# A change to a kernel

A Trainium2 kernel in raw Bass. Each change is traced through the code before it is run; then its result is given, and at the end why.

## The inputs

From the reference program:

~~~python
D_MODEL = 2048
BATCH = 1
SEQ = 256
DEPTH = 1
CHUNK = 64
Q_BLOCK = 128
ROPE_THETA = 10000.0
EPS = 1e-6
MIX_WIDTH = D_MODEL
HEAD_DIM = 128
A_WIDTH = MIX_WIDTH // 2
B_WIDTH = MIX_WIDTH - A_WIDTH
A_HEADS = A_WIDTH // HEAD_DIM
B_HEADS = B_WIDTH // HEAD_DIM
IDX_HEADS = 16
IDX_DIM = 64
TOPK_MAX = 256
SPLITS = (A_WIDTH, A_WIDTH, A_WIDTH, A_WIDTH, IDX_HEADS * IDX_DIM, IDX_DIM, IDX_HEADS,
          B_WIDTH, B_WIDTH, B_WIDTH, B_WIDTH)
N_IN = sum(SPLITS)
GRID_W = 64
N_Q_HEADS = 8
N_KV_HEADS = 2
Q_PER_KV = N_Q_HEADS // N_KV_HEADS
ATTN_W = N_Q_HEADS * HEAD_DIM
KV_W = N_KV_HEADS * HEAD_DIM
HYENA_W = D_MODEL - ATTN_W
HYENA_GROUPS = 8
HYENA_ORDER = 2
SHORT_TAPS = 3
FILTER_EMB = 33
FILTER_HIDDEN = 64
DECAY_TARGET = 1e-2
FAST_DECAY_PCT = 0.3
SLOW_DECAY_PCT = 1.5
IN_W = (HYENA_ORDER + 1) * HYENA_W + ATTN_W + 2 * KV_W + 2 * D_MODEL
D_FF = -(-8 * D_MODEL // (3 * 256)) * 256
_drawn_inputs = setup_inputs
def setup_inputs(seed=0):
    out = dict(first_inputs(seed))
    for name, value in second_inputs(seed + 1).items():
        if name != "x":
            out[name + "_2"] = value
    return out
def setup_inputs(seed=0):
    import zlib
    import numpy as np
    out = dict(_drawn_inputs(seed))
    spreads = {}
    factors = {'ada_b': 3.035,
     'norm_g': 7.099,
     'q_norm_g': 8.0,
     'k_norm_g': 8.0,
     'idx_k_norm_g': 8.0,
     'hgrn_lb_logits': 8.0,
     'hgrn_norm_g': 26.101,
     'b_gate_2': 64.0,
     'hy_conv_b_2': 51.432,
     'flt_b1_2': 64.0,
     'flt_b2_2': 64.0,
     'flt_b3_2': 64.0,
     'flt_freq_2': 64.0,
     'q_norm_g_2': 46.018,
     'k_norm_g_2': 37.933,
     'mix_norm_g_2': 3.631,
     'flt_w1_2': 8.0,
     'flt_w2_2': 8.0,
     'flt_w3_2': 8.0,
     'flt_w4_2': 8.0,
     'ffn_norm_g_2': 8.0}
    for name, (base, spread) in spreads.items():
        noise = np.random.default_rng([zlib.crc32(name.encode()), seed]).standard_normal(out[name].shape)
        drawn = base * np.exp(spread * noise) if base else spread * noise
        out[name] = jnp.asarray(drawn.astype(out[name].dtype))
    for name, factor in factors.items():
        out[name] = (out[name] * factor).astype(out[name].dtype)
    return out
~~~

## The kernel

This version passes the check below. Parts that the changes do not touch are left out, as marked.

~~~python
import math
from contextlib import ExitStack
import numpy as np
import concourse.bass as bass
from concourse import mybir
from concourse.alu_op_type import AluOpType as ALU
F32 = mybir.dt.float32
F32R = mybir.dt.float32r
I32 = mybir.dt.int32
ACT = mybir.ActivationFunctionType
AX = mybir.AxisListType
P = 128
SEQ = 256
TT = SEQ // P
D = 2048
KT = D // P
HD = 128
CHUNK = 64
EPS = 1e-6
A_W = 1024
NH = A_W // HD
IDX_H, IDX_D = 16, 64
TOPK = min(256, SEQ // 4)
A_Q, A_K, A_V, A_G, I_Q = (i * A_W for i in range(5))
I_K = 5 * A_W
I_W = I_K + IDX_D
R_Q = I_W + IDX_H
R_F, R_I, R_G = R_Q + A_W, R_Q + 2 * A_W, R_Q + 3 * A_W
N_IN = R_G + A_W
# ... lines 30 to 37 left out
EMB, HID = 33, 64
FK = 3
GW = 512
CK = 4
RING = 4
HT = 2
PARTS = CK // HT
HRING = 4
# ... lines 46 to 51 stand in the diff
PI_1, PI_2, PI_3 = 3.140625, 9.67502593994140625e-4, 1.509957990978376432e-7
ROUND = 12582912.0
# ... lines 54 to 57 left out
C_NORM, C_MIX, C_FFN, C_CW, C_CB, C_HB, C_AB = 0, KT, 2 * KT, 3 * KT, P, P + 24, P + 32
GROUPS_IN = ([(R_F + GW * q, GW) for q in range(2)] + [(R_Q + GW * q, GW) for q in range(2)]
             + [(R_I + GW * q, GW) for q in range(2)] + [(I_K, IDX_D + IDX_H)]
# ... lines 61 to 69 stand in the diff
AT_AT = 123
MIX_AT = 145
LEAD = 3
LAYER_AFTER = (11, 12)
EMBED_AFTER = (0, 0, 2, 3, 5, 6, 7, 8, 10, 11, 12)
QK2_ROOT_GROUP = 15
class Gemm:
# ... lines 77 to 90 left out
    def part(self, j, n=0):
        return self.n0 + self.parts * j + n
    def end(self):
        return self.part(self.groups)
class Spare:
# ... lines 96 to 102 stand in the diff
                self.over = True
            elif isinstance(x, int):
                self.since = x
            else:
                self.left -= x
    def rest(self):
        for _ in self.work:
            pass
        self.over = True
def build(nc, a, out):
    Gemm.chunks = Gemm.groups_before = 0
    ctx = ExitStack()
    with ctx:
        def sem(name):
            return ctx.enter_context(nc.semaphore(name))
        def sb(name, shape, dt=F32, stack=ctx):
            return stack.enter_context(nc.sbuf_tensor(name, shape, dt))
# ... lines 120 to 129 left out
        ones = sb("ones", [P, P])
        cols = sb("cols", [P, 2 * P])
        mod_cols = sb("mod_cols", [P, 2 * KT])
        g_col = sb("g_col", [P, KT])
        c_col = sb("c_col", [P, KT])
        c_sig = sb("c_sig", [P, KT])
# ... lines 136 to 139 left out
        hs = sb("hs", [P, 2, 16])
        nm = sb("nm", [P, 16])
# ... lines 142 to 147 stand in the diff
        w23 = sb("w23", [P, 2, P])
        h3T = sb("h3T", [P, P])
# ... lines 150 to 154 left out
        sn_rope = sb("sn_rope", [P, 5, 2 * TT * 96], F32, st)
# ... lines 156 to 198 left out
        mod_row = sb("mod_row", [P, 2 * D], F32, st)
        mod_part = sb("mod_part", [P, 2, GW], F32, st)
# ... lines 201 to 218 left out
        raw = sb("raw", [P, RING, CK, GW], F32, st)
# ... lines 220 to 228 left out
        proj = sb("proj", [P, TT, N_IN], F32, st)
        trig = sb("trig", [P, 2, TT, 96], F32, st)
        gains = sb("gains", [P, 4, HD], F32, st)
        st.close()
        gate_raw = [proj[:, c, A_Q:A_Q + CK * GW].rearrange("p (k n) -> p k n", k=CK) for c in range(2)]
        lb, lb_tmp = proj[:, :, I_Q:I_Q + A_W], xtmp[:].rearrange("p a n -> p (a n)")
        kc = proj[:, :, R_F:R_F + A_W]
        lf = ka = proj[:, :, A_G:A_G + A_W]
        qa = proj[:, :, R_G:R_G + A_W]
# ... lines 238 to 247 left out
        hbuf = sb("hbuf", [P, TT, D], F32, st)
# ... lines 249 to 263 left out
        merged = proj2[:, :, 0:D]
# ... lines 265 to 270 stand in the diff
            return a[name].rearrange("a (c k p) n -> (a c) p k n", k=CK, p=P)
        g_in = Gemm([(w1v, 0)], KT, len(GROUPS_IN), GROUPS_IN)
        g_o = Gemm([(view("w_out"), 0)], KT, 4)
# ... lines 274 to 279 left out
        v_chain, a_chain = sem("v_chain"), sem("a_chain")
        landed = [sem(f"landed{i}") for i in range(RING)]
        ada_used = sem("ada_used")
        mod_parts = sem("mod_parts")
        gate_landed = [sem(f"gate_landed{i}") for i in range(2)]
        gate_used = sem("gate_used")
# ... lines 286 to 289 left out
        n_ada = N_ADA - ADA_GATE
# ... lines 291 to 297 left out
        def stream(sp, gm, beside=None):
# ... lines 299 to 326 left out
        def multiply_group(pe, gm, j, stat, before=None, beside=None):
# ... lines 328 to 349 left out
        def multiply(pe, gm, stat, before=None):
            for j in range(gm.groups):
                multiply_group(pe, gm, j, stat, before if j == 0 else None)
        filled = sem("filled")
        used = {"v": sem("used_v"), "a": sem("used_a")}
# ... lines 355 to 357 left out
        def bank(pe, key, reader):
            u = len(order)
            if u >= len(pm):
                r, n = order[u - len(pm)]
                pe.wait_ge(used[r], n)
            count[reader] += 1
            order.append((reader, count[reader]))
            assert key not in units, key
            units[key] = (u, reader, count[reader])
            return pm[u % len(pm)]
        def content(eng, key, reader=None):
            u, r, n = units[key]
            if reader is not None:
                assert r == reader and seen[r] == n - 1, (key, r, n, seen)
                seen[r] = n
            eng.wait_ge(filled, u + 1)
            return pm[u % len(pm)]
        signals = {}
        def sig(name):
            if name not in signals:
                signals[name] = sem(name)
            return signals[name]
        block = ctx.enter_context(nc.Block())
# ... lines 381 to 401 left out
        def _(pe):
            def mm(o, l, r, start=True, stop=True, **kw):
                return nc.tensor.matmul(o, l, r, start=start, stop=stop, **kw)
            def drained(key):
                _, r, n = units[key]
                pe.wait_ge(used[r], n)
# ... lines 408 to 417 left out
            def turning(parts):
                todo = [(name, src, u) for name, src, k_tiles in parts for u in range(k_tiles // 2)]
                for x in todo[:3]:
                    turn_unit(*x)
                def before(n):
                    if n + 3 < len(todo):
                        turn_unit(*todo[n + 3])
                    name, _, u = todo[n]
                    drained((name, u))
                return before
# ... lines 428 to 466 left out
            for key, t_, n in (("ra", rows_a, P), ("rb", rows_b, P)):
# ... lines 468 to 492 stand in the diff
                    for t in range(TT):
                        o = ((h % 2) * TT + t) * P
                        i = nc.tensor.transpose(b[:, o:o + P], src[:, t, h * HD:h * HD + HD], ident[:])
                i.then_inc(filled, 1)
# ... lines 497 to 557 left out
            def index():
# ... lines 559 to 568 left out
                for t in range(TT):
                    nk = P * (t + 1)
                    for j in range(IDX_H // 2):
# ... lines 572 to 578 left out
                        m.then_inc(filled, 1)
                pe.wait_ge(gate_used, RING * ADA_GATE + 2)
                for j in range(ADA_GATE):
                    yield INDEX_AT[2] + IDX_H // 2 + j
                    mm(bank(pe, ("gate", j), "v")[:, :], ones[:], gate[:, j * GW:j * GW + GW]).then_inc(filled, 1)
            def attend_beside():
                for x, (name, c0) in enumerate((("q", A_Q), ("k", A_K))):
                    for u in range(NH // 2):
                        yield QK_AT + 2 * x + u // 2
                        pe.wait_ge(sig("qk_roped"), x + 1)
                        turn_heads_unit(name, proj[:, :, c0:c0 + A_W], u, "a")
                drained(("k", NH // 2 - 1))
                n = len(AT_STEPS)
                for i in range(n + 6):
                    yield AT_AT + i
# ... lines 594 to 619 left out
            def block_one():
                yield from recurrence()
                yield from index()
                yield from attend_beside()
                for u in range(6):
# ... lines 625 to 631 stand in the diff
            def turn_mix_in(n):
                if n in (2, 3):
                    turn_mix(n + 4)
                drained(("mix", n))
# ... lines 636 to 737 left out
        def _(dve):
            v = nc.vector
            links = [0]
            def link(ins):
                links[0] += 1
                ins.then_inc(v_chain, 1)
                dve.wait_ge(v_chain, links[0])
            def drained(key):
                _, r, n = units[key]
                dve.wait_ge(used[r], n)
            def turned_by(key):
                dve.wait_ge(filled, units[key][0] + 1)
# ... lines 750 to 834 left out
            def normalise(name):
                dve.wait_ge(sig(name + "_sq"), 4 * TT)
                link(v.tensor_reduce(hs[:, 0, 0:TT], hs[:, 1, 0:4 * TT].rearrange("p (t a) -> p t a", a=4), AX.X, ALU.add))
                v.tensor_scalar(hs[:, 0, 0:TT], hs[:, 0, 0:TT], 1.0 / D, EPS, ALU.mult, ALU.add).then_inc(sig(name + "_ms"), 1)
                dve.wait_ge(sig(name + "_root"), 1)
                link(v.reciprocal(hs[:, 0, 0:TT], hs[:, 0, 0:TT]))
                for t in range(TT):
                    link(v.tensor_scalar(hbuf[:, t], x_res[:, t], hs[:, 0, t:t + 1], None, ALU.mult))
                dve.sem_inc(sig(name + "_rows"), 1)
            def head_scale(name, src, n, d):
                m = hs[:, 0:2, 0:n]
                dve.wait_ge(sig(name + "_sq"), 1)
                link(v.tensor_reduce(m, src.rearrange("p t (h d) -> p t h d", d=d), AX.X, ALU.add))
                v.tensor_scalar(m, m, 1.0 / d, EPS, ALU.mult, ALU.add).then_inc(sig(name + "_ms"), 1)
                dve.wait_ge(sig(name + "_root"), 1)
                link(v.reciprocal(m, m))
                return m
# ... lines 852 to 921 left out
            v.tensor_copy(cols[:, P:2 * P], content(dve, "rb", "v")[:, 0:P]).then_inc(used["v"], 1)
            v.tensor_copy(w1T[:, 0, 0:EMB], content(dve, "w1", "v")[:, 0:EMB]).then_inc(used["v"], 1)
            drained("w1")
            w_, wh_, wl_ = (w1T[:, q, 0:EMB] for q in range(3))
            link(v.tensor_scalar(wh_, w_, 4097.0, None, ALU.mult))
# ... lines 927 to 956 stand in the diff
            def gate_row():
# ... lines 958 to 964 stand in the diff
                        x = v.scalar_tensor_tensor(acc, gate_raw[i % 2][:, k], c_sig[:, CK * c + k:CK * c + k + 1], acc,
                                                   ALU.mult, ALU.add)
                        if k < CK - 1:
                            x.then_inc(sig("gate_step"), 1)
                            dve.wait_ge(sig("gate_step"), 3 * i + k + 1)
                        else:
# ... lines 971 to 996 stand in the diff
                    link(v.tensor_scalar(kc[:, t], kc[:, t], -1.0, 1.0, ALU.mult, ALU.add))
# ... lines 998 to 1010 left out
                for h in range(NH + 1):
                    if h < NH:
# ... lines 1013 to 1033 left out
                        dve.sem_inc(sig("a_ready"), 1)
                    if h >= 1:
                        yield HEAD_AT + 2 * h + 1 + LEAD
                        b = content(dve, ("oT", h - 1), "v")
                        v.tensor_copy(heads(proj, R_Q)[:, :, h - 1], b[:, 0:TT * HD].rearrange("p (t d) -> p t d", d=HD))\
# ... lines 1039 to 1056 stand in the diff
                for t in range(TT):
                    nk = P * (t + 1)
# ... lines 1059 to 1061 left out
                    for j in range(IDX_H // 2):
# ... lines 1063 to 1071 left out
                        n += 1
                        dve.wait_ge(sig("relu_used"), n)
# ... lines 1074 to 1088 stand in the diff
                n = len(AT_STEPS)
                for i in range(n + 6):
                    yield AT_AT + i + LEAD
# ... lines 1092 to 1102 left out
                    if i >= 6:
# ... lines 1104 to 1109 left out
                        v.scalar_tensor_tensor(heads(proj, A_Q)[:, t, h], b[:, 0:HD], rs[:, x:x + 1],
                                               heads(proj, A_G)[:, t, h], ALU.mult, ALU.mult).then_inc(used["v"], 1)
                        if x in (n // 2 - 1, n - 1):
                            drained(("at1", "o", x))
                            dve.sem_inc(sig("mix_a"), 1)
            def gate_recurrence(n):
# ... lines 1116 to 1131 stand in the diff
                    for q, x in enumerate((cos_q, sin_q)):
                        i = v.tensor_tensor(turns[:, w, q].rearrange("p t (a h) -> p t a h", a=2),
                                            x.unsqueeze(2).to_broadcast([P, TT, 2, HD // 2]), g, ALU.mult)
                        i.then_inc(v_chain, 1)
# ... lines 1136 to 1138 left out
            def rotate_gained(x, w, t):
                n = x.shape[-2]
                t1, t2 = (flat_tmp[:, q * GW:q * GW + n * HD].rearrange("p (n a h) -> p n a h", n=n, a=2) for q in range(2))
                for q, o in enumerate((t1, t2)):
                    i = v.tensor_tensor(o.rearrange("p n a h -> p n (a h)"), x,
                                        turns[:, w, q, t].unsqueeze(1).to_broadcast([P, n, HD]), ALU.mult)
                    i.then_inc(v_chain, 1)
                    links[0] += 1
                dve.wait_ge(v_chain, links[0])
                x4 = x.rearrange("p n (a h) -> p n a h", a=2)
                v.tensor_tensor(x4[:, :, 0], t1[:, :, 0], t2[:, :, 1], ALU.subtract).then_inc(v_chain, 1)
# ... lines 1150 to 1157 stand in the diff
                v.tensor_scalar(hn[:, 0:TT], hn[:, 0:TT], 1.0 / IDX_D, EPS, ALU.mult, ALU.add).then_inc(sig("ki_ms"), 1)
                link(v.tensor_scalar(iw[:], proj[:, :, I_W:I_W + IDX_H], IDX_H ** -0.5, None, ALU.mult))
# ... lines 1160 to 1177 left out
                for x, (c0, j0) in enumerate(((A_Q, IN_Q), (A_K, IN_K))):
# ... lines 1179 to 1188 left out
                    if x == 0:
                        link(v.tensor_scalar(m, m, HD ** -0.5, None, ALU.mult))
                        dve.sem_inc(sig("qk_roped"), 1)
# ... lines 1192 to 1205 stand in the diff
            for n in range(g_in.parts):
# ... lines 1207 to 1221 left out
            def residual(gm, name, gated):
                def step(j):
                    pair = multiplied(dve, gm, j)
                    o = slice(GW * j, GW * j + GW)
                    x = x_res[:, :, o]
                    if gated:
                        tmp = xtmp[:].rearrange("p (t a) n -> p t (a n)", t=TT)
                        v.tensor_tensor(tmp, pair[:], gate[:, o].unsqueeze(1).to_broadcast([P, TT, GW]), ALU.mult)\
                         .then_inc(evac[pair_of(gm, j)], 1)
                        evacuated(dve, gm, j)
                        v.tensor_tensor(x, x, tmp, ALU.add).then_inc(sig(name + "_added"), 1)
                        dve.wait_ge(sig(name + "_added"), j + 1)
                    else:
                        v.tensor_tensor(x, pair[:], x, ALU.add).then_inc(evac[pair_of(gm, j)], 1)
                return step
            def filter_sum(e):
                dve.wait_ge(sig("z_in"), 32 * (e + 1))
                p_, e_, s_, b_, d_, t_ = (f_tmp[:, q] for q in range(6))
                acc = h3T[:]
                for j in range(FK):
                    z_, zh, zl = (z_k[:, e % 2, q, j] for q in range(3))
                    w_, wh, wl = (w1T[:, q, e * FK + j:e * FK + j + 1] for q in range(3))
# ... lines 1244 to 1450 left out
        def _(act):
            s = nc.scalar
            links = [0]
            def link(ins):
                links[0] += 1
                ins.then_inc(a_chain, 1)
                act.wait_ge(a_chain, links[0])
            def turned_by(key):
                act.wait_ge(filled, units[key][0] + 1)
# ... lines 1460 to 1465 left out
            def root(name):
                act.wait_ge(sig(name + "_ms"), 1)
                s.activation(hs[:, 0, 0:TT], hs[:, 0, 0:TT], ACT.Sqrt).then_inc(sig(name + "_root"), 1)
# ... lines 1469 to 1492 left out
                def step(j):
                    pair = multiplied(act, gm, j)
                    o = c0 + GW * j
                    s.activation(dst[:, :, o:o + gm.width(j)], pair[:, :, 0:gm.width(j)], ACT.Copy)\
                     .then_inc(evac[pair_of(gm, j)], 1)
                return step
            def squares_of(name, added):
                def step(j):
                    if j:
                        added(j - 1)
                        squares(name, j - 1)
# ... lines 1504 to 1554 left out
            act.sem_inc(sig("mod_read"), 2)
# ... lines 1556 to 1565 left out
            act.dma_start(gate[0:1, :], a["ada_b"][:, 2 * D:3 * D]).then_inc(sig("gate_row"), 16)
            act.wait_ge(sig("w23_clear"), 1)
            for q, name in enumerate(("flt_w2_2", "flt_w3_2")):
# ... lines 1569 to 1585 stand in the diff
            def roots(name, columns):
                act.wait_ge(sig(name + "_ms"), 1)
                for i, m in enumerate(columns):
                    s.activation(m, m, ACT.Sqrt).then_inc(sig(name + "_root"), 1)
            def read_in(j):
# ... lines 1591 to 1597 left out
                if j == IN_RQ - 1:
                    for q in range(2):
# ... lines 1600 to 1610 stand in the diff
                b = content(act, "dec", "a")
                s.activation(dec[:].rearrange("p h c -> p (h c)"), b[:, 0:4 * NH], ACT.Exp).then_inc(used["a"], 1)
                for m, (n, t) in enumerate(((0, 0), (0, 1), (1, 0), (1, 1))):
# ... lines 1614 to 1620 left out
                    s.activation(decays[1], b[:, :], ACT.Exp, scale=-1.0).then_inc(used["a"], 1)
                    for j in (1, 2):
                        yield D_AT[m] + j + LEAD
                        b = content(act, ("D", t, n, j), "a")
                        s.activation(decays[j + 1], b[:, :], ACT.Exp).then_inc(used["a"], 1)
# ... lines 1626 to 1639 stand in the diff
            def heads_turned(n):
                for x, (name, dst) in enumerate((("qa", qaT), ("ka", kaT), ("qb", qbT))):
# ... lines 1642 to 1644 left out
            def index():
# ... lines 1646 to 1652 left out
                for t in range(TT):
                    nk = P * (t + 1)
                    for j in range(IDX_H // 2):
# ... lines 1656 to 1659 left out
                        s.activation(sc_r[:, 2 * (n % 2):2 * (n % 2) + 2, 0:nk],
                                     b[:, :].rearrange("p (r n) -> p r n", r=2)[:, :, 0:nk], ACT.Relu,
                                     scale=IDX_D ** -0.5).then_inc(used["a"], 1)
                        act.wait_ge(used["a"], units[("ix", t, j)][2])
                        act.sem_inc(sig("relu_done"), 1)
                        n += 1
            def attend_beside():
                for x, (name, dst) in enumerate((("q", qT1), ("k", kT1))):
                    for u in range(NH // 2):
                        yield QK_AT + 2 * x + u // 2 + LEAD
                        head_unit(name, dst, u)
                n = len(AT_STEPS)
                for i in range(n + 2):
                    yield AT_AT + i + LEAD + 1
# ... lines 1674 to 1686 left out
            def norms():
                yield g_in.part(IN_S + 2, 1)
                roots("ki", (hn[:, 0:TT],))
                for x, (c0, j0) in enumerate(((A_Q, IN_Q), (A_K, IN_K))):
                    for q in range(2):
                        yield g_in.part(j0 + q + 1, HRING - 1)
                        evacuated(act, g_in, j0 + q)
                        for h in range(4 * q, 4 * q + 4):
                            for t in range(TT):
# ... lines 1696 to 1702 stand in the diff
                    m = hs[:, :, NH * x:NH * x + NH]
                    s.activation(m, m, ACT.Sqrt).then_inc(sig("qk_root"), 1)
                yield K_SCALED_AT
                act.wait_ge(sig("k_turned"), 1)
                for h in range(NH):
                    for t in range(TT):
                        k = heads(proj, A_K)[:, t, h]
# ... lines 1710 to 1724 stand in the diff
                    high(act, g_in, j, n)
                    if n == HRING - 2:
                        read_in(j - 1)
                    for work, share in beside:
# ... lines 1729 to 1735 stand in the diff
                if n == 0:
# ... lines 1737 to 1818 left out
        @block.sync
        def _(sp):
# ... lines 1821 to 1837 stand in the diff
            stream(sp, g_in, beside_in)
            def embedding(e):
                if e == 0:
                    sp.wait_ge(sig("mix_a"), 2)
# ... lines 1842 to 1864 left out
            for j in range(g_d.groups):
                o = slice(GW * j, GW * j + GW)
# ... lines 1867 to 1887 stand in the diff
          "q_norm_g_2", "k_norm_g_2", "w_br_hyena_2", "w_br_attn_2", "w_out_2", "ffn_norm_g_2", "w_ffn_gate_2",
# ... lines 1889 to 1965 left out
~~~

## The check

Each version is built for the chip and then run in the instruction-level simulator with its race detector on. The run must end, and the outputs must be finite and agree with the reference within bounds. A version can fail by a data race, a semaphore race, a deadlock, NaN or inf, wrong values, a read of memory that it has not written, or a refusal by the build. The simulator fills memory that was never written with NaN and refuses most reads of bytes that still belong to an earlier tile.

## Change 1, to the kernel above

~~~diff
--- before.py
+++ after.py
@@ -46,6 +46,7 @@
 FT_MAIN = 32
 NEG = -1.0e30
 ADA_GATE = 4
+ROWS_TURNED = 5
 N_ADA = 3 * D // GW
 REPLACED = -3.4e38
 MASKED = -3.0e38
@@ -61,9 +62,12 @@
              + [(I_Q + GW * q, GW) for q in range(2)] + [(A_Q + GW * q, GW) for q in range(8)]
              + [(R_G + GW * q, GW) for q in range(2)])
 IN_F, IN_RQ, IN_RI, IN_S, IN_IQ, IN_Q, IN_K, IN_V, IN_AG, IN_RG = 0, 2, 4, 6, 7, 9, 11, 13, 15, 17
+F_AT = 19
 D_AT = (25, 29, 33, 40)
 TURN_AT = (36, 47)
 HEAD_AT = 50
+OUT_AT = HEAD_AT + 2 * NH + 5
+GATE_AT = [12 + 22 * i // 5 for i in range(4 * ADA_GATE)]
 INDEX_AT = (86, 90, 104)
 QK_AT = 117
 K_SCALED_AT = 118
@@ -96,7 +100,7 @@
     def __init__(self, work):
         self.work, self.left, self.since, self.over = work, 0.0, 0, False
     def step(self, part, share=1e9):
-        self.left = min(self.left + share, max(share, 2.0))
+        self.left = min(self.left + share, max(share, 1.2))
         while not self.over and self.left > 0 and self.since <= part:
             x = next(self.work, None)
             if x is None:
@@ -142,6 +146,7 @@
         rs = sb("rs", [P, 16])
         iw = sb("iw", [P, TT, IDX_H])
         hn = sb("hn", [P, 8])
+        ho = sb("ho", [P, TT, NH])
         inv_f = sb("inv_f", [P, 96])
         pos_i = sb("pos_i", [P, TT], I32)
         pos_f = sb("pos_f", [P, TT])
@@ -265,6 +270,7 @@
         y_t = [proj2[:, c // 4, D + (c % 4) * SEQ:D + (c % 4) * SEQ + SEQ] for c in range(8)]
         ps = [ctx.enter_context(nc.psum_tensor(f"ps{i}", [P, TT, GW], F32)) for i in range(2)]
         pm = [ctx.enter_context(nc.psum_tensor(f"pm{i}", [P, GW], F32)) for i in range(4)]
+        mod_bank = ps[1][:, 1]
         w1v = a["w_in"].rearrange("a (c k p) n -> (a c) p k n", k=CK, p=P)
         w2v = a["w_in_2"].rearrange("a (c k p) n -> (a c) p k n", k=CK, p=P)
         def view(name):
@@ -468,25 +474,28 @@
                 nc.tensor.transpose(bank(pe, key, "v")[:, 0:n], t_[:], ident[:]).then_inc(filled, 1)
             nc.tensor.transpose(bank(pe, "w1", "v")[:, 0:EMB], w1_rows[:], ident[0:EMB, 0:EMB]).then_inc(filled, 1)
             pe.wait_ge(sig("c_silu"), 1)
-            n_mod = N_ADA - ADA_GATE
-            with pe.Fori(0, n_mod // 2) as g:
-                for b_ in range(2):
-                    pe.wait_ge(sig("mod_read"), g * 2 + (b_ + 1))
-                    for c in (0, 2):
-                        pe.wait_ge(landed[c], g * 32 + 16 * (b_ + 1))
-                        for k in range(CK):
-                            m = mm(ps[b_][0:1, 0, :], c_sig[:, CK * c + k:CK * c + k + 1], raw[:, c, k],
-                                   start=(c == 0 and k == 0), stop=False)
-                        m.then_inc(ada_used, 1)
-                    pe.wait_ge(mod_parts, g * 4 + 2 * (b_ + 1))
-                    mm(ps[b_][0:1, 0, :], ones[:, 0:1], mod_part[:, b_], start=False, stop=True).then_inc(sig("mod_sum"), 1)
-            pe.wait_ge(sig("mod_read"), n_mod + 2)
-            b = bank(pe, "mod", "v")
-            for j in range(2 * KT):
+            for g in range(n_ada):
+                pe.wait_ge(sig("mod_read"), g + 1)
+                for c in (0, 2):
+                    pe.wait_ge(landed[c], 16 * (g + 1))
+                    for k in range(CK):
+                        m = mm(ps[g % 2][0:1, 0, :], c_sig[:, CK * c + k:CK * c + k + 1], raw[:, c, k],
+                               start=(c == 0 and k == 0), stop=False)
+                    m.then_inc(ada_used, 1)
+                pe.wait_ge(mod_parts, 2 * g + 2)
+                mm(ps[g % 2][0:1, 0, :], ones[:, 0:1], mod_part[:, g % 2], start=False, stop=True).then_inc(sig("mod_sum"), 1)
+                if g == ROWS_TURNED:
+                    pe.wait_ge(sig("h1_rows"), 1)
+                    turn_h1 = turning([("h1", hbuf, KT)])
+                    b = mod_bank
+                if g >= ROWS_TURNED:
+                    pe.wait_ge(sig("mod_read"), g + 2)
+                    for j in range(0 if g == ROWS_TURNED else 4 * (g - 1), 4 * g):
+                        mm(b[:, j:j + 1], mod_row[0:1, j * P:j * P + P], ones[0:1, 0:1])
+            pe.wait_ge(sig("mod_read"), n_ada + 2)
+            for j in range(4 * (n_ada - 1), 4 * n_ada):
                 m = mm(b[:, j:j + 1], mod_row[0:1, j * P:j * P + P], ones[0:1, 0:1])
-            m.then_inc(filled, 1)
-            pe.wait_ge(sig("h1_rows"), 1)
-            drained("mod")
+            m.then_inc(sig("mod_turned"), 1)
             def turn_heads_unit(name, src, u, reader):
                 b = bank(pe, (name, u), reader)
                 for h in (2 * u, 2 * u + 1):
@@ -625,7 +634,6 @@
                     yield MIX_AT + u
                     turn_mix(u)
             beside = Spare(block_one())
-            turn_h1 = turning([("h1", hbuf, KT)])
             for j in range(g_in.groups):
                 multiply_group(pe, g_in, j, halves, turn_h1 if j == 0 else None, beside if j else None)
             assert beside.over
@@ -927,30 +935,66 @@
             link(v.tensor_tensor(wl_, wh_, w_, ALU.subtract))
             link(v.tensor_tensor(wh_, wh_, wl_, ALU.subtract))
             link(v.tensor_tensor(wl_, w_, wh_, ALU.subtract))
+            def before_products():
+                dve.wait_ge(sig("lb_in"), 16)
+                v.tensor_tensor(lb_tmp, lb[:, 0], lb[:, 1], ALU.max).then_inc(v_chain, 1)
+                links[0] += 1
+                dve.wait_ge(v_chain, links[0])
+                yield 1.2
+                for q in range(2):
+                    v.tensor_tensor(lb[:, q], lb[:, q], lb_tmp, ALU.subtract).then_inc(sig("lb_less"), 1)
+                    yield 1.2
+                normalise("h1")
+                yield 4.0
+                dve.wait_ge(sig("rope_in"), 32)
+                link(v.tensor_copy(pos_f[:], pos_i[:]))
+                for q in range(2):
+                    for t in range(TT):
+                        link(v.tensor_scalar(trig[:, q, t], inv_f[:], pos_f[:, t:t + 1], None, ALU.mult))
+                yield 1.2
+                flat = trig[:].rearrange("p a t n -> p (a t n)")
+                yield from sine(sn_rope, flat, flat, 2 * TT * 96, TT * 96, lambda i: link(i))
+                yield 0.6
+                dve.wait_ge(sig("lb_exp"), 1)
+                link(v.tensor_tensor(lb_tmp, lb[:, 0], lb[:, 1], ALU.add))
+                yield 1.2
+                for q in range(2):
+                    c = slice(q * GW, q * GW + GW)
+                    i = v.reciprocal(lb_tmp[:, c], lb_tmp[:, c])
+                    i.then_inc(v_chain, 1)
+                    links[0] += 1
+                    yield 3.3
+                dve.wait_ge(v_chain, links[0])
+                link(v.tensor_tensor(lb[:, 0], lb[:, 0], lb_tmp, ALU.mult))
+                yield 1.2
+                link(v.tensor_scalar(lb[:, 1], lb[:, 0], -1.0, 1.0, ALU.mult, ALU.add))
+            cos_q, sin_q = trig[:, 0, :, 0:HD // 2], trig[:, 1, :, 0:HD // 2]
+            cos_i, sin_i = trig[:, 0, :, HD // 2:96], trig[:, 1, :, HD // 2:96]
+            ki = proj[:, :, I_K:I_K + IDX_D].rearrange("p t (h d) -> p t h d", d=IDX_D)
             dve.wait_ge(sig("c_silu"), 1)
-            with dve.Fori(0, (N_ADA - ADA_GATE) // 2) as g:
-                for b_ in range(2):
-                    dve.wait_ge(sig("mod_read"), g * 2 + (b_ + 1))
-                    n = 0
-                    for c in (1, 3):
-                        dve.wait_ge(landed[c], g * 32 + 16 * (b_ + 1))
-                        for k in range(CK):
-                            w_ = c_sig[:, CK * c + k:CK * c + k + 1]
-                            if c == 1 and k == 0:
-                                i = v.tensor_scalar(mod_part[:, b_], raw[:, c, k], w_, None, ALU.mult)
-                            else:
-                                i = v.scalar_tensor_tensor(mod_part[:, b_], raw[:, c, k], w_, mod_part[:, b_], ALU.mult, ALU.add)
-                            if k < CK - 1:
-                                n += 1
-                                i.then_inc(sig("mod_step"), 1)
-                                dve.wait_ge(sig("mod_step"), g * (4 * (CK - 1)) + (2 * (CK - 1) * b_ + n))
-                            else:
-                                i.then_inc(mod_parts, 1)
-                                dve.wait_ge(mod_parts, g * 4 + (2 * b_ + c // 2 + 1))
-            normalise("h1")
-            b = content(dve, "mod", "v")
-            v.tensor_tensor(mod_cols[:], b[:, 0:2 * KT], cols[:, C_AB:C_AB + 2 * KT], ALU.add).then_inc(used["v"], 1)
-            drained("mod")
+            early = Spare(before_products())
+            for g in range(n_ada):
+                dve.wait_ge(sig("mod_read"), g + 1)
+                n = 6 * g
+                for c in (1, 3):
+                    dve.wait_ge(landed[c], 16 * (g + 1))
+                    for k in range(CK):
+                        w_ = c_sig[:, CK * c + k:CK * c + k + 1]
+                        if c == 1 and k == 0:
+                            i = v.tensor_scalar(mod_part[:, g % 2], raw[:, c, k], w_, None, ALU.mult)
+                        else:
+                            i = v.scalar_tensor_tensor(mod_part[:, g % 2], raw[:, c, k], w_, mod_part[:, g % 2], ALU.mult, ALU.add)
+                        if k < CK - 1:
+                            n += 1
+                            i.then_inc(sig("mod_step"), 1)
+                            dve.wait_ge(sig("mod_step"), n)
+                        else:
+                            i.then_inc(mod_parts, 1)
+                            dve.wait_ge(mod_parts, 2 * g + c // 2 + 1)
+                    early.step(0, 2.6)
+            early.rest()
+            dve.wait_ge(sig("mod_turned"), 1)
+            link(v.tensor_tensor(mod_cols[:], mod_bank[:, 0:2 * KT], cols[:, C_AB:C_AB + 2 * KT], ALU.add))
             link(v.scalar_tensor_tensor(g_col[:], mod_cols[:, KT:2 * KT], 1.0, cols[:, C_NORM:C_NORM + KT], ALU.add, ALU.mult))
             first_group(g_in, halves_of("h1", KT, 0, lambda k: g_col[:, k:k + 1], lambda k: mod_cols[:, k:k + 1]))
             drained(("h1", KT // 2 - 1))
@@ -958,7 +1002,7 @@
                 dve.wait_ge(sig("gate_row"), 16)
                 for i in range(ADA_GATE * RING):
                     g, c = i // RING, i % RING
-                    yield g_in.part(i // 2 + 2)
+                    yield GATE_AT[i]
                     dve.wait_ge(gate_landed[i % 2], 16 * (i // 2 + 1))
                     acc = gate[:, g * GW:g * GW + GW]
                     for k in range(CK):
@@ -971,26 +1015,14 @@
                             x.then_inc(gate_used, 1)
                             dve.wait_ge(gate_used, 2 + i + 1)
                         yield 0.7
-            cos_q, sin_q = trig[:, 0, :, 0:HD // 2], trig[:, 1, :, 0:HD // 2]
-            cos_i, sin_i = trig[:, 0, :, HD // 2:96], trig[:, 1, :, HD // 2:96]
-            ki = proj[:, :, I_K:I_K + IDX_D].rearrange("p t (h d) -> p t h d", d=IDX_D)
-            def lower_bound():
-                yield g_in.part(1)
-                dve.wait_ge(sig("lb_in"), 16)
-                v.tensor_tensor(lb_tmp, lb[:, 0], lb[:, 1], ALU.max).then_inc(sig("lb_max"), 1)
-                yield g_in.part(2, 1)
-                dve.wait_ge(sig("lb_sum"), 1)
-                for q in range(2):
-                    c = slice(q * GW, q * GW + GW)
-                    i = v.reciprocal(lb_tmp[:, c], lb_tmp[:, c])
-                    i.then_inc(v_chain, 1)
-                    links[0] += 1
-                    yield 3.3
-                dve.wait_ge(v_chain, links[0])
-                link(v.tensor_tensor(lb[:, 0], lb[:, 0], lb_tmp, ALU.mult))
-                link(v.tensor_scalar(lb[:, 1], lb[:, 0], -1.0, 1.0, ALU.mult, ALU.add))
-                dve.sem_inc(sig("lb_ready"), 1)
             def recurrence():
+                for t in range(TT):
+                    yield F_AT + 2 * t
+                    dve.wait_ge(sig("rf_sig"), 1)
+                    f = proj[:, t, R_F:R_F + A_W]
+                    link(v.tensor_tensor(f, f, lb[:, 1], ALU.mult))
+                    yield F_AT + 2 * t + 1
+                    v.tensor_tensor(f, f, lb[:, 0], ALU.add).then_inc(sig("f_ready"), 1)
                 yield D_AT[0] + LEAD
                 dve.wait_ge(sig("lf_ready"), TT)
                 for t in range(TT):
@@ -1039,18 +1071,23 @@
                          .then_inc(used["v"], 1)
                 drained(("oT", NH - 1))
                 dve.sem_inc(sig("or_ready"), 1)
-                yield HEAD_AT + 2 * NH + 1 + LEAD + 3
-                m = head_scale("or", qa, NH, HD)
-                yield 2.4
+                for t in range(TT):
+                    yield OUT_AT + LEAD - 1 + t
+                    dve.wait_ge(sig("or_sq"), t + 1)
+                    link(v.tensor_reduce(ho[:, t], qa[:, t].rearrange("p (h d) -> p h d", d=HD), AX.X, ALU.add))
+                v.tensor_scalar(ho[:], ho[:], 1.0 / HD, EPS, ALU.mult, ALU.add).then_inc(sig("or_ms"), 1)
+                yield OUT_AT + LEAD + 3
+                dve.wait_ge(sig("or_root"), 1)
+                link(v.reciprocal(ho[:], ho[:]))
                 dve.wait_ge(sig("gains_in"), 64)
                 for t in range(TT):
                     for h in range(NH):
                         o = heads(proj, R_Q)[:, t, h]
-                        i = v.scalar_tensor_tensor(o, o, m[:, t, h:h + 1], gains[:, 3], ALU.mult, ALU.mult)
+                        i = v.scalar_tensor_tensor(o, o, ho[:, t, h:h + 1], gains[:, 3], ALU.mult, ALU.mult)
                         i.then_inc(v_chain, 1)
                         links[0] += 1
                         if h % 4 == 3:
-                            yield 1.2
+                            yield OUT_AT + LEAD + 4 + 2 * t + h // 4
                 dve.wait_ge(v_chain, links[0])
             def index():
                 n = 0
@@ -1074,15 +1111,17 @@
                         yield 0.4 * (t + 1)
                     s, w = sc_i[:, t, 0:nk], sc_w[:, t, 0:nk]
                     link(v.tensor_copy(w, s))
-                    for _ in range(TOPK // 8):
+                    for r in range(TOPK // 8):
+                        if r % 2 == 0:
+                            yield INDEX_AT[1 + t] + IDX_H // 2 + LEAD + r // 2
                         link(v.max(top8[:, t], w))
                         link(v.match_replace(w, top8[:, t], w, REPLACED))
-                        yield 0.7 + 0.3 * t
+                    yield INDEX_AT[1 + t] + IDX_H // 2 + LEAD + TOPK // 16
                     link(v.tensor_tensor(w, w, s, ALU.not_equal))
                     link(v.tensor_scalar(sel_add[:, t, 0:nk], w, -1.0, -NEG, ALU.add, ALU.mult))
                     yield 0.6
                 for j in range(ADA_GATE):
-                    yield INDEX_AT[2] + IDX_H // 2 + j + LEAD
+                    yield INDEX_AT[2] + IDX_H // 2 + 2 + j // 2 + LEAD
                     v.tensor_copy(gate[:, j * GW:j * GW + GW], content(dve, ("gate", j), "v")[:, :]).then_inc(used["v"], 1)
                     yield 0.7
             def attend_beside():
@@ -1116,16 +1155,6 @@
                 evacuated(dve, g_in, IN_RG + n)
                 o = proj[:, :, R_Q + n * GW:R_Q + n * GW + GW]
                 v.tensor_tensor(o, o, proj[:, :, R_G + n * GW:R_G + n * GW + GW], ALU.mult).then_inc(sig("mix_r"), 1)
-            def rope_angles():
-                dve.wait_ge(sig("rope_in"), 32)
-                link(v.tensor_copy(pos_f[:], pos_i[:]))
-                for q in range(2):
-                    for t in range(TT):
-                        link(v.tensor_scalar(trig[:, q, t], inv_f[:], pos_f[:, t:t + 1], None, ALU.mult))
-                yield 1.2
-                flat = trig[:].rearrange("p a t n -> p (a t n)")
-                yield from sine(sn_rope, flat, flat, 2 * TT * 96, TT * 96, lambda i: link(i))
-                yield 0.6
             def turn_tables():
                 for w in range(2):
                     g = gains[:, w].unsqueeze(1).to_broadcast([P, TT, HD]).rearrange("p t (a h) -> p t a h", a=2)
@@ -1150,8 +1179,6 @@
                 links[0] += 1
                 link(v.tensor_tensor(x4[:, :, 1], t1[:, :, 1], t2[:, :, 0], ALU.add))
             def queries_and_keys():
-                yield g_in.part(1)
-                yield from rope_angles()
                 yield g_in.part(IN_S + 1, 4)
                 evacuated(dve, g_in, IN_S)
                 yield from head_squares(ki, 1, IDX_D, hn[:, 0:TT].unsqueeze(2))
@@ -1192,14 +1219,13 @@
                     else:
                         dve.sem_inc(sig("k_turned"), 1)
             def block_one():
-                yield from lower_bound()
                 yield from recurrence()
                 yield from index()
                 yield from attend_beside()
                 yield g_in.part(IN_RG + 1, LEAD)
                 gate_recurrence(0)
             chain, gate_work, head_work = Spare(block_one()), Spare(gate_row()), Spare(queries_and_keys())
-            beside = ((chain, 1e9), (gate_work, 0.7), (head_work, 1.2))
+            beside = ((chain, 1e9), (gate_work, 1.0), (head_work, 1.2))
             last = g_in.groups - 1
             groups(g_in, range(1, last), None, beside)
             mix = halves_in("mix", KT // 2)
@@ -1569,17 +1595,19 @@
                 for hf_ in range(2):
                     r = slice(hf_ * HID, hf_ * HID + HID)
                     act.dma_start(w23[r, q, r], a[name][0]).then_inc(sig("w23_in"), 16)
+            turned_by("w1")
+            act.dma_start(lb, a["hgrn_lb_logits"].unsqueeze(0).to_broadcast([P, 2, A_W])).then_inc(sig("lb_in"), 16)
             act.wait_ge(sig("x_in"), 16)
             for j in range(D // GW):
                 squares("h1", j)
-            with act.Fori(0, (N_ADA - ADA_GATE) // 2) as g:
-                for b_ in range(2):
-                    act.wait_ge(sig("mod_sum"), g * 2 + (b_ + 1))
-                    s.activation(mod_row[0:1, bass.ds(g * (2 * GW) + b_ * GW, GW)], ps[b_][0:1, 0, :], ACT.Copy)\
-                     .then_inc(sig("mod_read"), 1)
-            root("h1")
+            for g in range(n_ada):
+                act.wait_ge(sig("mod_sum"), g + 1)
+                s.activation(mod_row[0:1, g * GW:g * GW + GW], ps[g % 2][0:1, 0, :], ACT.Copy).then_inc(sig("mod_read"), 1)
+                if g == 0:
+                    root("h1")
+                    act.wait_ge(sig("lb_less"), 2)
+                    s.activation(lb, lb, ACT.Exp).then_inc(sig("lb_exp"), 1)
             first_group(g_in)
-            act.dma_start(lb, a["hgrn_lb_logits"].unsqueeze(0).to_broadcast([P, 2, A_W])).then_inc(sig("lb_in"), 16)
             for q, name in enumerate(("q_norm_g", "k_norm_g", "idx_k_norm_g", "hgrn_norm_g")):
                 w = IDX_D if q == 2 else HD
                 act.dma_start(gains[:, q, 0:w], a[name][0].partition_broadcast(P)).then_inc(sig("gains_in"), 16)
@@ -1600,11 +1628,8 @@
                         evacuated(act, g_in, IN_F + q)
                     act.sem_inc(sig("rf_sig"), 1)
             def recurrence():
-                yield g_in.part(2)
-                act.wait_ge(sig("lb_less"), 2)
-                s.activation(lb, lb, ACT.Exp).then_inc(sig("lb_exp"), 1)
                 for t in range(TT):
-                    yield D_AT[0] - 2 + LEAD + t
+                    yield F_AT + 4 + t
                     act.wait_ge(sig("f_ready"), t + 1)
                     s.activation(lf[:, t], kc[:, t], ACT.Ln).then_inc(sig("lf_ready"), 1)
                 yield D_AT[0] - 1 + LEAD
@@ -1626,14 +1651,15 @@
                     act.wait_ge(used["a"], units[("D", t, n, 2)][2])
                     act.sem_inc(sig("decays"), 3)
                 yield from heads_turned(1)
-                yield HEAD_AT + 2 * NH + 2 + LEAD
+                yield OUT_AT
                 act.wait_ge(sig("or_ready"), 1)
                 act.dma_start(sc_i[:], a["adm"]).then_inc(sig("adm_in"), 16)
-                s.activation(qa, proj[:, :, R_Q:R_Q + A_W], ACT.Square).then_inc(sig("or_sq"), 1)
-                yield HEAD_AT + 2 * NH + 4 + LEAD
+                for t in range(TT):
+                    yield OUT_AT + t
+                    s.activation(qa[:, t], proj[:, t, R_Q:R_Q + A_W], ACT.Square).then_inc(sig("or_sq"), 1)
+                yield OUT_AT + LEAD + 2
                 act.wait_ge(sig("or_ms"), 1)
-                m = hs[:, 0:2, 0:NH]
-                s.activation(m, m, ACT.Sqrt).then_inc(sig("or_root"), 1)
+                s.activation(ho[:], ho[:], ACT.Sqrt).then_inc(sig("or_root"), 1)
             def head_unit(name, dst, u):
                 b = content(act, (name, u), "a")
                 s.activation(dst[:, 2 * u:2 * u + 2].rearrange("p h n -> p (h n)"), b[:, :], ACT.Copy).then_inc(used["a"], 1)
@@ -1696,7 +1722,7 @@
                                 i = s.activation(sq_junk, heads(proj, c0)[:, t, h], ACT.Square,
                                                  accum_out=hs[:, t, NH * x + h:NH * x + h + 1])
                                 link(i)
-                            yield 0.6
+                            yield 0.9
                     act.sem_inc(sig("qk_sq"), 1)
                     yield g_in.part(j0 + 2, 7)
                     act.wait_ge(sig("qk_ms"), x + 1)
@@ -1710,15 +1736,23 @@
                         i = s.activation(k, k, ACT.Copy, scale=hs[:, t, NH + h:NH + h + 1])
                         i.then_inc(a_chain, 1)
                         links[0] += 1
-                    yield 0.6
+                    yield 0.7
                 act.wait_ge(a_chain, links[0])
                 act.sem_inc(sig("qk_roped"), 1)
             def block_one():
                 yield from recurrence()
                 yield from index()
                 yield from attend_beside()
-            chain, norm_work = Spare(block_one()), Spare(norms())
-            beside = ((chain, 1e9), (norm_work, 1.2))
+            def gate_loads():
+                ada_v = a["ada_w"][0].rearrange("(p k) n -> p k n", k=KT)
+                for i in range(ADA_GATE * RING):
+                    yield GATE_AT[0] - LEAD if i < 2 else GATE_AT[i - 2] + 4
+                    g, c = i // RING, i % RING
+                    act.wait_ge(gate_used, i + 1)
+                    act.dma_start(gate_raw[i % 2], ada_v[:, CK * c:CK * c + CK, 2 * D + g * GW:2 * D + g * GW + GW])\
+                       .then_inc(gate_landed[i % 2], 16)
+            chain, norm_work, gate_work = Spare(block_one()), Spare(norms()), Spare(gate_loads())
+            beside = ((chain, 1e9), (norm_work, 1.2), (gate_work, 1e9))
             last = g_in.groups - 1
             for j in range(1, g_in.groups):
                 for n in range(g_in.parts):
@@ -1729,7 +1763,7 @@
                         work.step(g_in.part(j, n), share)
                     if j == last and n >= MIX_AT + LEAD - g_in.part(last):
                         highs(HT, HT * (n + g_in.part(last) - MIX_AT - LEAD))
-            assert chain.over and norm_work.over
+            assert chain.over and norm_work.over and gate_work.over
             ahead = MIX_AT + LEAD - g_in.part(last)
             for n in range(g_o.parts):
                 high(act, g_o, 0, n)
@@ -1821,17 +1855,11 @@
             ada_v = a["ada_w"][0].rearrange("(p k) n -> p k n", k=KT)
             for c in range(RING):
                 sp.dma_start(raw[:, c], ada_v[:, CK * c:CK * c + CK, 0:GW]).then_inc(landed[c], 16)
-            with sp.Fori(1, N_ADA - ADA_GATE) as g:
+            for g in range(1, n_ada):
                 for c in range(RING):
-                    sp.wait_ge(mod_parts if c % 2 else ada_used, g * 2 + (c // 2 - 1))
-                    sp.dma_start(raw[:, c], ada_v[:, CK * c:CK * c + CK, bass.ts(g, GW)]).then_inc(landed[c], 16)
+                    sp.wait_ge(mod_parts if c % 2 else ada_used, 2 * g + c // 2 - 1)
+                    sp.dma_start(raw[:, c], ada_v[:, CK * c:CK * c + CK, GW * g:GW * g + GW]).then_inc(landed[c], 16)
             def beside_in(j):
-                for i in range(2 * j - 2, 2 * j):
-                    if 0 <= i < ADA_GATE * RING:
-                        g, c = i // RING, i % RING
-                        sp.wait_ge(gate_used, i + 1)
-                        sp.dma_start(gate_raw[i % 2], ada_v[:, CK * c:CK * c + CK, 2 * D + g * GW:2 * D + g * GW + GW])\
-                          .then_inc(gate_landed[i % 2], 16)
                 if j == g_in.groups - 1:
                     sp.wait_ge(filled, units[("at1", "s", len(AT_STEPS) - 1)][0] + 1)
                     sp.dma_start(x_res[:], a["x"].rearrange("a (t p) n -> p (a t) n", p=P)).then_inc(sig("x_again"), 16)
@@ -1867,21 +1895,6 @@
                 evacuated(sp, g_d, j)
                 sp.dma_start(out_rows[:, :, o], x_res[:, :, o]).then_inc(sig("out_written"), 16)
             sp.wait_ge(sig("out_written"), 16 * g_d.groups)
-        @block.gpsimd
-        def _(pool):
-            pool.wait_ge(sig("lb_in"), 16)
-            pool.wait_ge(sig("lb_max"), 1)
-            for q in range(2):
-                nc.gpsimd.tensor_tensor(lb[:, q], lb[:, q], lb_tmp, ALU.subtract).then_inc(sig("lb_less"), 1)
-            pool.wait_ge(sig("lb_exp"), 1)
-            nc.gpsimd.tensor_tensor(lb_tmp, lb[:, 0], lb[:, 1], ALU.add).then_inc(sig("lb_sum"), 1)
-            pool.wait_ge(sig("lb_ready"), 1)
-            pool.wait_ge(sig("rf_sig"), 1)
-            for t in range(TT):
-                f = proj[:, t, R_F:R_F + A_W]
-                nc.gpsimd.tensor_tensor(f, f, lb[:, 1], ALU.mult).then_inc(sig("f_scaled"), 1)
-                pool.wait_ge(sig("f_scaled"), t + 1)
-                nc.gpsimd.tensor_tensor(f, f, lb[:, 0], ALU.add).then_inc(sig("f_ready"), 1)
 INPUTS = ["x", "c", "positions", "ada_w", "ada_b", "norm_g", "w_in", "q_norm_g", "k_norm_g", "idx_k_norm_g",
           "hgrn_lb_logits", "hgrn_norm_g", "w_out", "mix_norm_g_2", "w_in_2", "b_gate_2", "hy_conv_w_2", "hy_conv_b_2",
           "flt_w1_2", "flt_b1_2", "flt_w2_2", "flt_b2_2", "flt_w3_2", "flt_b3_2", "flt_w4_2", "flt_freq_2", "hy_bias_2",
~~~

### Trace

1. The diff, hunk by hunk.
 - Constants: ROWS_TURNED = 5, F_AT = 19, OUT_AT = 50 + 16 + 5 = 71, GATE_AT = 12 + 22·i//5 for 16 entries (12, 16, 20, 25, ... 78); Spare cap 2.0 becomes 1.2.
 - New SBUF `ho` [P, 2, 8]; `mod_bank = ps[1][:, 1]`.
 - PE: the modulation Fori is unrolled to n_ada = 8 trips, and mod columns go to mod_bank instead of a pm bank.
 - PE: `turn_h1` moves into the loop at g == 5.
 - DVE: `before_products` runs beside the modulation loop and takes over lower bound, normalise and rope; it also takes over gpsimd's subtract and add.
 - DVE: gate steps re-timed; f = f·lb1 + lb0 enters `recurrence`; output norm uses `ho`; top-k yields re-timed.
 - ACT: lb load moved early after `turned_by("w1")`; root and Exp at g == 0; Square per t; gate loads moved here from sync.
 - Sync: unrolled loads; gate loads removed. Gpsimd block removed.

2. Modulation loop counts. N_ADA = 3·2048/512 = 12, n_ada = 12 − 4 = 8. Sync at g = 1: c = 0 waits ada_used ≥ 2 + 0 − 1 = 1, c = 1 waits mod_parts ≥ 1, c = 2 waits ada_used ≥ 2, c = 3 waits mod_parts ≥ 2. PE raises ada_used after c = 0 then c = 2, so trip g leaves 2g + 2. DVE mod_parts after c = 1 is 2g + 1 and after c = 3 is 2g + 2, and it waits `2 * g + c // 2 + 1`: 2g + 1, then 2g + 2. At g = 7, 15 and 16. The mod_step total: 6g + 1..6g + 6; agrees. These close.

3. mod_part and ps reuse. Does DVE overwrite mod_part[:, g % 2] while PE reads it? DVE waits mod_read ≥ g + 1. ACT sends `sem_inc(mod_read, 2)` up front, then one per trip, so g + 1 means trip g − 2 was copied, after PE's mod_sum of g − 2. PE waits the same before starting bank ps[g % 2]. Closed.

4. mod_bank. ps[b] is [P, 2, 512] fp32, two banks of 2 KiB; ps[1][:, 1] is its second. Modulation sums use only ps[b][0:1, 0, :], other banks. At g = 5 the wait is mod_read ≥ 7, meaning copies 0..4 done; the loop j in range(0, 20) reads mod_row columns 0..2559 = chunks 0..4. At g = 6, wait 8, j 20..23 (chunk 5); range(4·5, 24). At g = 7, wait 9, j 24..27 (chunk 6). After: wait 10, j 28..31 (chunk 7). All 32 columns are written once. Default start=True clears written bits only, not data, by the Trainium skill's PSUM page, and each matmul writes its own column. Only the last carries mod_turned; TensorE completes in order, by its TensorE page. DVE then reads mod_bank. Next writer of ps[1]: g_in group pairs; that first needs the halves that DVE makes after mod_cols, linked. Closed.

5. Does PE waiting mod_read inside the loop deadlock? At g = 5 PE has issued mod_sum for 5; mod_read ≥ 7 needs ACT copies 0..4, all issued. h1_rows: at g = 5 PE waits for DVE's `normalise("h1")`, which must run before DVE blocks on PE. DVE at trip g needs mod_read ≥ g + 1 and landed for g; sync's c = 0 and c = 2 loads for g need ada_used of trip g − 1. With PE stopped in trip 5 after mod_sum 6: ada_used = 12, so loads for trip 6 go out; landed[1] and [3] at trip 6 need mod_parts 11 and 12. DVE trip 6 needs mod_read ≥ 7, which holds. Trip 7 needs mod_read ≥ 8 (copy 5), which holds since mod_sum 6 was issued; landed[1] for trip 7 waits behind c = 0 on sync's queue, ada_used ≥ 13, which needs PE. So DVE must reach the rows by its step calls of trips 0..6.

6. The budget in `early.step(0, 2.6)`: left = min(left + 2.6, max(2.6, 1.2)) = 2.6 each trip; resumes while left > 0. Trip 0 (after c = 1): first yield 1.2 → 1.4, second 1.2 → 0.2, third: 1.2 → −1.0. The indentation puts `early.step` inside the c loop, so 14 steps by trip 6; if once per trip, seven. Next step: left = 1.6, runs normalise, yields 4.0. So normalise occurs in the second step, by trip 1 at latest. h1_rows is then raised well before trip 7.

7. What normalise waits on: h1_sq ≥ 8 and h1_root. ACT `squares` precede its loop; root("h1") sits at ACT's g == 0 after mod_sum ≥ 1. If DVE's second step falls in trip 0 after c = 3, mod_parts 2 is already raised, so PE can make mod_sum 1; ACT then copies and runs root, waiting on h1_ms, which DVE has sent. Closed. Then ACT waits lb_less ≥ 2, sent in the first step. ACT's Exp on lb needs no DVE work beyond it. Step order on ACT: lb load before squares, so lb_in's wait in step one is met. lb_in needs `turned_by("w1")`, PE's transpose with filled, early and before c_silu. Closed.

8. lb sits in proj[:, :, I_Q:I_Q+1024]. Why wait on w1? Perhaps w1_rows or the other row tiles overlap that region. The transposes run in order ra, rb, w1, so the wait orders the load after all three reads. Region left out; lb_tmp is xtmp, and `lb_tmp` overlap with earlier xtmp use is also left out.
 Exp reads lb after two signalled subtracts; DVE's add waits lb_exp. The subtract of q = 1 reads lb_tmp from max, linked. The reciprocals are written after linked add, and then waited for through v_chain. lb[:, 0] mult then lb[:, 1] linked. Closed.

9. v_chain across generators: `i.then_inc(v_chain,1); links[0] += 1; yield` leaves one unwaited increment while other DVE work may link. A later link waits for the larger total, on the same in-order engine; the total counts both. Fine. The nested step in modulation uses its own semaphores.

10. head_scale's hs: does h1's hs clash with rope or with squares? normalise closes with links. turn_h1: `turning` issues three turn_units at g = 5 into pm banks through `bank`. Those units enter `order` with a reader, formerly after ("mod"). Units read `drained` on DVE in first_group. Closed. PE's three turn_units in g = 5 touch hbuf, ordered by h1_rows.

11. trig, sn_rope in before_products: proj and trig aliases. sn_rope is in the overlay stack; its neighbours could coincide with raw or mod_row. Formerly rope ran after the modulation, at g_in.part(1); now it runs while raw, mod_row and mod_part live. The offsets of sn_rope (5·384·4 = 7680 bytes), line 150 onward, with stack switches at lines 156 to 198, are left out. mod_row and mod_part are declared in another region, with st, and raw later still. Does sn_rope share bytes with mod_row? `st` may be restarted between them and the lines do not show it. trig follows proj in one stack with raw-to-proj lines 220–228 hidden. The printed lines do not show an overlap.

12. lb in proj versus hbuf/raw: proj shares a stack with `trig` and `gains`; hbuf is declared after a close that restarts beneath. hbuf is live with proj through h1 halves. Early lb newly meets modulation buffers and the row tiles rows_a, rows_b and w1_rows, and the wait on w1 indicates the latter.

13. recurrence: DVE waits rf_sig, multiplies, links, adds with f_ready per t. lb[:, 1] was finished by early.rest(). I_Q columns are overwritten from group 7 (IN_IQ) on. Group 7's read_in by ACT comes at part 66; PARTS = 2 per chunk, KT/CK = 4 chunks gives PARTS·4 = 8 parts. HRING = 4 is 'n' ring; g_in.part(7) = n0 + 8·7 if parts is 8, i.e. 56, well after F_AT + 3 = 22. If parts is 4, group 0..18 would take 76 parts; AT_AT 123 and MIX_AT 145 ≈ 19·8 support 8. F_AT 19 is after group 1 ends at 16 and its read at part 2·8 + 2 = 18 on ACT. rf_sig issued at j == 1 by ACT at part 18. F_AT = 19 follows. Lf is A_G, ready at 23+ before D_AT − 1 + 3 = 27. Closed.

14. f order on ACT: chain step at part 23 waits f_ready ≥ 1, sent by DVE at 19–20. DVE at 19 waits rf_sig, sent by ACT at 18. No cycle.

15. Output norm: ACT at 71, 72 squares into qa, or_sq 1 and 2. qa is A-width at R_G; IN_RG groups write from part 146 on, later. DVE at 71 + 3 − 1 = 73, 74; or_ms is sent once after tensor_scalar on ho. Is that tensor_scalar ordered after the reduces? Both are linked. ACT Sqrt at 76 on or_ms; DVE reciprocal at 78 waits or_root. The last yields are 71 + 3 + 4 + 2 + 1 = 81, before INDEX_AT[0] = 86. or_ready comes before: DVE last oT at HEAD_AT + 17 + 3 = 70; ACT at 71. Closed.

16. Gate loads: ACT i < 2 at part 9, waits gate_used ≥ i + 1 (two initial increments assumed from `2 + i + 1`). i = 2 at GATE_AT[0] + 4 = 16, gate_used ≥ 3, from DVE's i = 0 at 12. DVE i waits gate_landed. DVE gate_work share 1.0 with yield 0.7 may lag part by part, but ACT would just wait. Could it cycle? DVE i = 15 at 78 waits load 15 issued at GATE_AT[13] + 4 = 73. DVE's budget delays only move i later in DVE order; ACT waiting at load i for gate_used i + 1 blocks ACT's `high` of the next part, on which DVE's low and then PE depend. DVE must send i − 2 before it blocks on parts past ACT's: it sits 4 parts ahead. A gate step's four chained ops cost a yield of 0.7 each; part share 1.0 per part, 4 or 5 parts spacing gives ample room. gate_raw aliases proj A_Q..+2048 = A_Q and A_K, written by groups 9 to 12, from part 82 on; last gate step ends about 78–79. With read_in at part(10)+2 = 82 by ACT. ACT read of group 9 over gate_raw after gate step 15? GATE_AT[15] = 78, and PE's ("gate", j) waits gate_used separately. The direct order of DVE's read at 78 and ACT's copy at 82 comes through ACT's own wait in read_in at j == IN_Q: `act.wait_ge(gate_used, RING * ADA_GATE + 2)`. In-order DVE completion carries the earlier gate steps, and each step waits on gate_used itself. Closed.

17. Top-k: INDEX_AT[1 + t] + 8 + 3 + r//2, TOPK//8 = 8 rounds, last 90 + 15 = 105 for t = 0. For t = 1: INDEX_AT[2] = 104: scores expected near 104..112 + 3 = 107+, top-k 115–119. t = 0's score start is INDEX_AT[0] or [1], hidden; t = 0 top-k from 90 + 8 + 3 = 101 fits. PE gate row: 104 + 8 + j = 112..115; DVE content at 104 + 8 + 2 + j//2 + 3 = 117, 117, 118, 118. DVE top-k for t = 1 ends at 119 first; later in program order, so the gate copies run at 119. PE j = 3 at 115 and then q units at 117 use reader "a"; each pm bank reuse of a gate unit waits used["v"]. PE at 117 onward needs banks freed by gate copies at DVE 119: a PE bank wait at part 117 for DVE 119 needs DVE to progress past parts 118, 119, which needs PE slots in the four-deep ring: 119 − 117 = 2 < 4. QK units 117–120 number eight: units at u//2, two per part; four gate units fill all four banks, so PE's first q unit at 117 waits the gate 0 copy. DVE reaching 119 needs its halves for parts up to 119 + LEAD-related produce order; LEAD = 3 already encodes DVE running three parts ahead of PE, so DVE step 119 corresponds to PE 116. No cycle.

18. Weighing. Counts, banks and schedules all close; the riskiest access is the rope and lower-bound work, moved into the modulation loop over overlay memory: the lb load is closed by `turned_by("w1")`, lb itself by lb_less and lb_exp, mod_bank by mod_turned. Sn_rope's placement is not printed. The forecast is a pass, with a possible data race on overlay bytes as the residue.

Verdict before the run: it passes the check (chance of passing: 66 in 100).

### Result

The version deadlocked.

~~~text
DeadlockException: Deadlock detected!
simulate(): machine quiescent with 21 timeline(s) still parked — deadlock:
  core 0 I-11416: parked on SemWait { wait: SyncWait { sync_type: semaphore, id: 111, ant_name: Some("hi_done"), wait_mode: sem_ge_imm, wait_value: Some(124), wait_reg: None }, receive_overhead_ns: 7 }
  core 0 I-15547: parked on SemWait { wait: SyncWait { sync_type: semaphore, id: 116, ant_name: Some("filled"), wait_mode: sem_ge_imm, wait_value: Some(98), wait_reg: None }, receive_overhead_ns: 8 }
[cut]
~~~

## Trying a fix

The cut message shows two of 21 waits: likely DVE needing the activation half of part 123 (`hi_done` 124), and ACT at part 122 in `head_unit("k", 0)` (`filled` 98). PE turns k only after `qk_roped` reaches 2, which `norms` sends after eight key heads. With the cap at 1.2 and `yield 0.7`, parts 118 to 121 scale 2, 2, 2 and 1 heads. The eighth and the signal fall to part 122, but `chain` is stepped before `norm_work` there and blocks. The old cap 2.0 and cost 0.6 gave 4, 2 and 2 heads, then the signal at 121. The signal must leave by 121. Restoring 0.6 alone fails: two heads a part leave the budget at zero, so the signal still waits for 122. A cost of 0.5 keeps the new cap and the stepping order.

~~~diff
--- before.py
+++ after.py
@@ -1737,5 +1737,5 @@
                         i.then_inc(a_chain, 1)
                         links[0] += 1
-                    yield 0.7
+                    yield 0.5
                 act.wait_ge(a_chain, links[0])
                 act.sem_inc(sig("qk_roped"), 1)
~~~

At 0.5 the budget scales 3 heads at part 118, 2 at 119 and 3 at 120, and leaves 0.8 at 121 for the signal, one part before `chain` asks for k. No semaphore count or buffer changes; `k_turned` is still awaited first. The remaining risk is a second fault in attention or later that the deadlock hid, or a different reader behind `filled` 98. A pass is more likely. Chance of passing: 82 in 100.

The patched version passed the check.

The pass bears out the diagnosis: `yield 0.5` alone removes the deadlock, so nothing hidden behind it fails in the simulator; the patched version was not run on a chip. That `filled` 98 stands for the first k unit, and `hi_done` 124 for part 123, is read from counts that rest in part on left-out lines and a cut message. It cures the fault without an added wait and keeps the 1.2 cap, but gives up the change's 0.7 spacing of the key heads. The margin is one part and still rests on budget arithmetic. Stepping `norm_work` before `chain` would be another place to mend, untested.

## Why change 1 failed

A signal whose consequence the same engine awaits must be issued earlier in that engine's program. `Spare.step` turns budget into program order, and `beside` puts `chain` before `norm_work`, so within one part the wait precedes the signal. The rule comes from the code. Before the change, the saved budget of up to 2.0 and the cost of 0.6 together put the signal a part ahead of that wait. On a chip the same waits cannot be met, so it would hang (not run); the Trainium skill's hang page names unsatisfiable semaphore waits as a cause.

The trace in hindsight. No step visited `yield 0.7` in K scaling, nor the effect on `norm_work` of `max(share, 1.2)`. Step 6 applied the new cap only to `early.step(0, 2.6)`, where it changes nothing because the share is larger.

Step 17 came closest. It counted "QK units 117–120" and concluded "No cycle", but tested only bank reuse and the ring. It left out `pe.wait_ge(sig("qk_roped"), x + 1)`, whose second increment comes from ACT's `norms`. Running `Spare.step` by hand for the key heads, and comparing the result with `QK_AT + 2 * x + u // 2 + LEAD`, would have shown the cycle.

Step 18's claim that "Counts, banks and schedules all close" therefore covered a schedule that was never counted. Its residue, a possible race on overlay bytes, did not appear: the patched version passes with that placement unchanged.

Step 15 also has a wrong number: the DVE reciprocal is at `OUT_AT + LEAD + 3` = 77, not 78. It is still after the Sqrt at 76, so that step's conclusion stands. Step 6's "= 2.6 each trip" is wrong too: a step that starts in debt gets less, as its own next figure of 1.6 shows, and `early.step` runs twice a trip. Its conclusion also stands.

To carry over. When a change alters a budget cap or the cost of a yield in work interleaved by part, rerun the budget to find the part where each signal is sent. Compare it with the part where the same engine waits on that signal's consequence, including the order of the work lists within a part.
